# A change to a kernel

A Trainium2 kernel in Tile. Each change is traced through the code before it is run; then its result is given, and at the end why.

## The inputs

From the reference program:

~~~python
D_MODEL = 1024
BATCH = 1
SEQ = 256
DEPTH = 2
N_MIXERS = 2
N_SELF_HEADS = 12
N_MEM_HEADS = 4
HEAD_DIM = 64
SELF_WIDTH = N_SELF_HEADS * HEAD_DIM
MEM_WIDTH = N_MEM_HEADS * HEAD_DIM
MIX_WIDTH = SELF_WIDTH + MEM_WIDTH
N_MEM = 256
D_FF = -(-8 * D_MODEL // (3 * 256)) * 256
FOX_Q_BLOCK = 128
MOBA_BLOCK = 256
MOBA_TOPK = 3
MOBA_Q_CHUNK = 32
N_FOX_LAYERS = (DEPTH + 1) // 2
N_MOBA_LAYERS = DEPTH // 2
FOX_PROJ = 3 * SELF_WIDTH + N_SELF_HEADS + MEM_WIDTH
MOBA_PROJ = 3 * SELF_WIDTH + MEM_WIDTH
NEG = -1e30
RMS_EPS = 1e-6
kernel_name = "hybrid_fox_moba_memory_trunk"
_drawn_inputs = setup_inputs
def setup_inputs(seed: int = 0) -> dict:
    key = jax.random.key(seed)
    ks = jax.random.split(key, 14)
    f32 = jnp.float32
    x = jax.random.normal(ks[0], (BATCH, SEQ, D_MODEL), f32)
    mem = jax.random.normal(ks[1], (BATCH, N_MEM, D_MODEL), f32)
    norm_mix = 1.0 + 0.02 * jax.random.normal(ks[2], (DEPTH, D_MODEL), f32)
    norm_mem = 1.0 + 0.02 * jax.random.normal(ks[3], (DEPTH, D_MODEL), f32)
    norm_ffn = 1.0 + 0.02 * jax.random.normal(ks[4], (DEPTH, D_MODEL), f32)
    norm_final = 1.0 + 0.02 * jax.random.normal(ks[5], (D_MODEL,), f32)
    w_in_fox = jax.random.normal(ks[6], (N_FOX_LAYERS, D_MODEL, FOX_PROJ), f32) * D_MODEL ** -0.5
    b_fgate = jax.random.uniform(ks[7], (N_FOX_LAYERS, N_SELF_HEADS), f32, 1.0, 4.0)
    w_in_moba = jax.random.normal(ks[8], (N_MOBA_LAYERS, D_MODEL, MOBA_PROJ), f32) * D_MODEL ** -0.5
    w_mem_kv = jax.random.normal(ks[9], (DEPTH, D_MODEL, 2 * MEM_WIDTH), f32) * D_MODEL ** -0.5
    w_out = jax.random.normal(ks[10], (DEPTH, MIX_WIDTH, D_MODEL), f32) * MIX_WIDTH ** -0.5
    w_gate_up = jax.random.normal(ks[11], (DEPTH, D_MODEL, 2 * D_FF), f32) * D_MODEL ** -0.5
    w_down = jax.random.normal(ks[12], (DEPTH, D_FF, D_MODEL), f32) * D_FF ** -0.5
    return {"x": x, "mem": mem, "norm_mix": norm_mix, "norm_mem": norm_mem,
            "norm_ffn": norm_ffn, "norm_final": norm_final, "w_in_fox": w_in_fox,
            "b_fgate": b_fgate, "w_in_moba": w_in_moba, "w_mem_kv": w_mem_kv,
            "w_out": w_out, "w_gate_up": w_gate_up, "w_down": w_down}
def setup_inputs(seed=0):
    import zlib
    import numpy as np
    out = dict(_drawn_inputs(seed))
    spreads = {}
    factors = {'norm_mix': 3.76, 'norm_mem': 8.0, 'norm_ffn': 2.828, 'norm_final': 2.701}
    for name, (base, spread) in spreads.items():
        noise = np.random.default_rng([zlib.crc32(name.encode()), seed]).standard_normal(out[name].shape)
        drawn = base * np.exp(spread * noise) if base else spread * noise
        out[name] = __import__('jax').numpy.asarray(drawn.astype(out[name].dtype))
    for name, factor in factors.items():
        out[name] = (out[name] * factor).astype(out[name].dtype)
    return out
~~~

## The kernel

This version passes the check below.

~~~python
from contextlib import ExitStack, nullcontext
import numpy as np
import concourse.bass as bass
import concourse.tile as tile
from concourse import mybir
from concourse._compat import with_exitstack
F32 = mybir.dt.float32
F32R = mybir.dt.float32r
BF16 = mybir.dt.bfloat16
AF = mybir.ActivationFunctionType
ALU = mybir.AluOpType
AX = mybir.AxisListType
PE, DVE, ACT, POOL, SP = (getattr(mybir.EngineType, e) for e in ("PE", "DVE", "Activation", "Pool", "SP"))
P = 128
D = 1024
S = 256
NT = S // P
KD = D // P
H = 12
HM = 4
DH = 64
SW = H * DH
MW = HM * DH
DFF = 2816
FC = 256
NFC = DFF // FC
NEG = -1e30
EPS = 1e-6
UNIT = 2048
HALF = UNIT // 2
HEAD = 384
RAW = 2 * (S + SW + H)
WORK_BUFS = 7
PAIR_BUFS = 3
WARM = 12
FACTORS_AT = 2
MEM_AHEAD = 3
MEM_AT = (1, 1)
GATE_PARTS = 3
IDLE = ((7, 2, 2), (3, 2, 2))
IDLE_MEM = (1, 1)
SOFTMAX_STEPS = (2, 3)
TURN_STEPS = 2
URGENT = 75
def _slopes():
    return (2.0 ** (-8.0 * np.arange(1, H + 1, dtype=np.float32) / np.float32(H))).astype(np.float32)
def _constants():
    i = np.arange(P)
    ident = np.eye(P, dtype=np.float32)
    prefix = np.concatenate(
        [np.where(i[:, None] <= i[None, :], -1.0, 0.0), np.full((P, P), -1.0)], axis=1
    ).astype(np.float32)
    dist = i[:, None] + P - np.arange(2 * P)[None, :]
    mask = np.where(dist < 0, NEG, 0.0).astype(np.float32)
    dist = np.where(dist < 0, 3e38, dist).astype(np.float32)
    return [ident, prefix, mask, dist]
class Plan:
    def __init__(self, a):
        self.shapes, self.blocks, self.U = [], [], {}
        U = self.U
        xT = np.ascontiguousarray(a["x"][0].T)
        memT = np.ascontiguousarray(a["mem"][0].T)
        for i in range(2):
            w = a["w_in_fox"][0] if i == 0 else a["w_in_moba"][0]
            nv = SW + (H if i == 0 else 0)
            U["vf", i] = []
            for u in range(4):
                cols = w[:, 2 * SW:2 * SW + nv]
                if i == 0:
                    cols = np.concatenate([xT, cols], axis=1)
                U["vf", i].append(self.unit([cols], 2 * u, 2, 0, cols.shape[1]))
            for g in range(3):
                if g == MEM_AT[i]:
                    if i == 0:
                        U["memT", 0] = self.unit([memT], 0, KD, 0, S)
                        self.mkv(a, 0)
                    U["qm", i] = self.unit([w], 0, KD, 2 * SW + nv, MW)
                U["qk", i, g] = [self.unit([w[:, :SW], w[:, SW:]], 4 * u, 4, g * 2 * P, 2 * P) for u in range(2)]
            U["out", i] = [self.unit([a["w_out"][i]], 2 * j, 2, 0, D) for j in (3, 0, 1, 2)]
            U["gu", i], U["dn", i] = {}, {}
            wgu = a["w_gate_up"][i]
            for c in range(NFC):
                U["gu", i][c, 0] = self.gate_up(wgu, 2 * c)
                if c == NFC - 1:
                    U["gu", i][c, 1] = self.gate_up(wgu, 2 * c + 1)
                if c > 0:
                    U["dn", i][c - 1] = self.unit([a["w_down"][i]], 2 * (c - 1), 2, 0, D)
                if c < NFC - 1:
                    U["gu", i][c, 1] = self.gate_up(wgu, 2 * c + 1)
            U["dn", i][NFC - 1] = self.unit([a["w_down"][i]], 2 * (NFC - 1), 2, 0, D)
            if i == 0:
                U["memT", 1] = self.unit([memT], 0, KD, 0, S)
                self.mkv(a, 1)
    def mkv(self, a, i):
        self.U["mkv", i] = [self.unit([a["w_mem_kv"][i]], 4 * u, 4, 0, 2 * MW) for u in range(2)]
    def gate_up(self, w, f):
        w = w.reshape(KD, P, 2, DFF // P, P)[:, :, :, f]
        self.blocks.append(w.transpose(1, 2, 0, 3).reshape(-1))
        self.shapes.append((2 * KD, 1, P))
        return len(self.shapes) - 1
    def unit(self, ws, k0, nk, c0, n):
        parts = [w[k0 * P:(k0 + nk) * P, c0:c0 + n].reshape(nk, P, n) for w in ws]
        self.blocks.append(np.stack(parts, axis=2).transpose(1, 0, 2, 3).reshape(-1))
        self.shapes.append((nk, len(ws), n))
        return len(self.shapes) - 1
@with_exitstack
def trunk(ctx: ExitStack, tc: tile.TileContext, plan, stream, x, gains, norm_final, square, mem, out):
    nc = tc.nc
    cp = ctx.enter_context(tc.tile_pool(name="const", bufs=1))
    wp = ctx.enter_context(tc.tile_pool(name="weights", bufs=4))
    ap = ctx.enter_context(tc.tile_pool(name="acts", bufs=2))
    sp = ctx.enter_context(tc.tile_pool(name="small", bufs=4))
    dp = ctx.enter_context(tc.tile_pool(name="dram", bufs=1, space=bass.MemoryType.DRAM))
    pp = ctx.enter_context(tc.tile_pool(name="psum", bufs=8, space=bass.MemoryType.PSUM))
    gT = cp.tile([P, KD, 6], F32, name="gT")
    nc.scalar.dma_start(gT.rearrange("p k j -> p (k j)"), gains)
    sq = cp.tile([P, square.shape[1]], F32, name="sq")
    h = [cp.tile([P, D], F32, name=f"h{t}") for t in range(NT)]
    ident = sq[:, 0:P]
    prefix = sq[:, P:3 * P]
    mask = sq[:, 3 * P:5 * P]
    dist = sq[:, 5 * P:7 * P]
    slopes = _slopes()
    bfg = sq[:, 7 * P:7 * P + H]
    minus_half = cp.tile([P, 1], F32, name="minus_half")
    nc.gpsimd.memset(minus_half, -0.5)
    mem_t = [ap.tile([P, 2, 512], F32, tag="probs", name=f"mem{t}", bufs=3).rearrange("p a s -> p (a s)") for t in range(NT)]
    def load_x():
        for t in range(NT):
            nc.sync.dma_start(h[t], x[0, t * P:(t + 1) * P, :])
        nc.sync.dma_start(sq, square)
    def bank(name):
        return Bank(pp.tile([P, 512], F32, tag="bank", name=name))
    class Bank:
        def __init__(self, t):
            self.t, self.fresh = t, True
        def mm(self, o, lhsT, rhs, stop=False):
            nc.tensor.matmul(o, lhsT, rhs, start=self.fresh, stop=stop, skip_group_check=True)
            self.fresh = False
    U = plan.U
    raw_only = {U["memT", 0], U["memT", 1]}
    halves = [(i, j * (sh[0] // 2), sh[0] // 2) for i, sh in enumerate(plan.shapes) if i not in raw_only for j in range(2)]
    starts = np.concatenate([[0], np.cumsum([P * int(np.prod(sh)) for sh in plan.shapes])])
    ready, raws, counts = {}, {}, [0, 0]
    AHEAD, FETCH = 5, 3
    ahead = [AHEAD]
    def fetch():
        i = counts[0]
        if i == U["mkv", 0][1]:
            for t in range(NT):
                nc.sync.dma_start(mem_t[t], mem[0, t * P:(t + 1) * P, :])
        sh = plan.shapes[i]
        n = int(np.prod(sh))
        raw = wp.tile([P, RAW], F32, tag="raw", name=f"raw{i}", bufs=4)
        raws[i] = raw[:, :n].rearrange("p (a b c) -> p a b c", a=sh[0], b=sh[1])
        src = stream[int(starts[i]):int(starts[i + 1])].rearrange("(p c) -> p c", p=P)
        cuts = [0, n // 2, n] if i == 0 else [0, n]
        for c0, c1 in zip(cuts, cuts[1:]):
            yield lambda c0=c0, c1=c1: nc.sync.dma_start(raw[:, c0:c1], src[:, c0:c1])
        counts[0] += 1
    def fetch_to(n):
        while counts[0] < min(len(plan.shapes), n):
            for f in fetch():
                f()
    def split():
        i, k0, nk = halves[counts[1]]
        fetch_to(i + 1 + FETCH)
        sh = plan.shapes[i][1:]
        with_x = i in U["vf", 0]
        if with_x:
            sh = (1, sh[1] - S)
        n = nk * sh[0] * sh[1]
        hi = wp.tile([P, HALF], F32R, tag="hi", name=f"hi{i}_{k0}", bufs=7)
        lo = wp.tile([P, HALF], F32R, tag="lo", name=f"lo{i}_{k0}", bufs=7)
        src = raws[i][:, k0, 0, S:] if with_x else raws[i][:, k0:k0 + nk].rearrange("p a b c -> p (a b c)")
        for c0, c1 in ((0, HEAD), (HEAD, n)) if counts[1] == 0 else ((0, n),):
            nc.scalar.activation(hi[:, c0:c1], src[:, c0:c1], AF.Copy)
            if with_x and c0 == 0:
                split_first(i, k0)
            nc.vector.tensor_sub(lo[:, c0:c1], src[:, c0:c1], hi[:, c0:c1].bitcast(F32))
        hv, lv = (v[:, :n].rearrange("p (a b c) -> p a b c", a=nk, b=sh[0]) for v in (hi, lo))
        for kk in range(nk):
            ready[i, k0 + kk] = (hv[:, kk], lv[:, kk], counts[1])
        counts[1] += 1
    def weights(i, kk):
        while (i, kk) not in ready:
            split()
        while counts[1] < min(len(halves), ready[i, kk][2] + 1 + ahead[0]):
            split()
        return ready[i, kk][:2]
    def split_ps(hi, lo, ps, scale=None):
        if scale is None:
            nc.scalar.activation(hi, ps, AF.Copy)
            nc.vector.tensor_sub(lo, ps, hi.bitcast(F32))
        else:
            nc.scalar.activation(hi, ps, AF.Identity, scale=scale)
            nc.vector.scalar_tensor_tensor(lo, ps, scale, hi.bitcast(F32), op0=ALU.mult, op1=ALU.subtract)
    def mean_square(src, name):
        junk = ap.tile([P, D], BF16, tag="work", name=f"junk_{name}", bufs=WORK_BUFS)
        ms = sp.tile([P, 1], F32, tag="ms", name=f"ms_{name}")
        nc.scalar.activation(junk[:, :src.shape[-1]], src, AF.Square, scale=D ** -0.5, accum_out=ms)
        return ms
    def factor(src, name):
        ms = mean_square(src, name)
        return inverse_root(ms, EPS, name)
    powers = []
    def inverse_root(ms, more, name):
        me = sp.tile([P, 1], F32, tag="me", name=f"me_{name}")
        nc.vector.tensor_scalar_add(me, ms, more)
        rs = sp.tile([P, 1], F32, tag="rs", name=f"rs_{name}", bufs=8)
        powers.append(nc.gpsimd.tensor_tensor(rs, me, minus_half, op=ALU.pow).ins)
        return rs
    def spread(rs, name, scales, tag):
        b = bank(f"rsb_ps_{name}")
        for t in range(NT):
            b.mm(b.t[:, t * P:(t + 1) * P], rs[t].to_broadcast([P, P]), ident, stop=True)
        n = len(scales)
        r = ap.tile([P, n, S], F32, tag=f"rsb_{tag}", name=f"rsb_{name}", bufs=1)
        for j, v in enumerate(scales):
            nc.scalar.activation(r[:, j, :], b.t[:, :S], AF.Copy, scale=v)
        return r
    def xposed(name):
        xs = ap.tile([P, KD, 2, S], F32R, tag="x", name=f"x_{name}", bufs=2)
        return xs[:, :, 0, :], xs[:, :, 1, :], xs
    def transpose_x(src, t, half, banks):
        for j in range(4):
            b = banks[2 * half + j // 2]
            k = half * 4 + j
            nc.tensor.transpose(b.t[:, (j % 2) * S + t * P:(j % 2) * S + (t + 1) * P], src[:, k * P:(k + 1) * P], ident)
    def split_t(half, gain, dst, banks):
        for j in range(4):
            b = banks[2 * half + j // 2]
            k = half * 4 + j
            split_ps(dst[0][:, k, :], dst[1][:, k, :], b.t[:, (j % 2) * S:(j % 2 + 1) * S], gT[:, k, gain:gain + 1])
    def split_x(i, gain, dst, ks=range(KD)):
        fetch_to(i + 1)
        for k in ks:
            split_ps(dst[0][:, k, :], dst[1][:, k, :], raws[i][:, k, 0, :], gT[:, k, gain:gain + 1])
    x0 = xposed("x0")
    def split_first(i, kk):
        k = 2 * U["vf", 0].index(i) + kk
        split_ps(x0[0][:, k, :], x0[1][:, k, :], raws[i][:, kk, 0, :S], gT[:, k, 0:1])
    def tok(xs, k, t):
        return xs[0][:, k, t * P:(t + 1) * P], xs[1][:, k, t * P:(t + 1) * P]
    def prod(b, o, st, mv, stop):
        b.mm(o, st[0], mv[0])
        b.mm(o, st[1], mv[0])
        b.mm(o, st[0], mv[1], stop=stop)
    vsb = [cp.tile([P, H, DH], F32, name=f"v{t}") for t in range(NT)]
    fd = dp.tile([H, S], F32, name="fd")
    fk = cp.tile([P, H, S], F32, name="fk")
    mks = [cp.tile([P, 2, 2 * S], F32R, name=f"mk{p}") for p in range(HM // 2)]
    mvs = [cp.tile([P, HM, DH], F32, name=f"mv{t}") for t in range(NT)]
    HOME = [slice(a * DH, (a + 1) * DH) for a in range(2)]
    def no_lo(dst):
        for a in range(2):
            nc.gpsimd.memset(dst[HOME[1 - a], a, S:].bitcast(F32), 0.0)
    rs_mem = []
    rsb_mem = []
    def mem_kv(i):
        xs = xposed(f"mem{i}")
        split_x(U["memT", i], 2 + i, xs, range(MEM_AHEAD))
        yield
        kb, vb = bank(f"mk_ps{i}"), bank(f"mv_ps{i}")
        for u in range(2):
            for kk in range(4):
                wh, wl = weights(U["mkv", i][u], kk)
                k = 4 * u + kk
                mv_ = (xs[0][:, k, :], xs[1][:, k, :])
                if k + MEM_AHEAD < KD:
                    split_x(U["memT", i], 2 + i, xs, (k + MEM_AHEAD,))
                for p in range(HM // 2):
                    c = slice(p * P, (p + 1) * P)
                    prod(kb, kb.t[:, p * S:(p + 1) * S], (wh[:, 0, c], wl[:, 0, c]), mv_, k == KD - 1)
                for t in range(NT):
                    c = slice(MW, 2 * MW)
                    prod(vb, vb.t[:, t * S:(t + 1) * S], tok(xs, k, t), (wh[:, 0, c], wl[:, 0, c]), k == KD - 1)
                if kk % 2 and k < KD - 1:
                    yield
        if i == 0:
            rsb_mem.append(spread(rs_mem, "mem", (1.0,), "mem")[:, 0, :])
        mk = ap.tile([P, HM // 2, S], F32, tag="work", name=f"mk{i}", bufs=WORK_BUFS)
        nc.vector.tensor_mul(mk, kb.t.rearrange("p (a s) -> p a s", a=2), rsb_mem[0].unsqueeze(1).to_broadcast([P, 2, S]))
        for p in range(HM // 2):
            split_keys(mks[p], mk[:, p])
        for t in range(NT):
            nc.scalar.activation(mvs[t][:, :, 0:DH], vb.t[:, t * S:(t + 1) * S].rearrange("p (a d) -> p a d", d=DH),
                                 AF.Copy, scale=rs_mem[t])
        yield
    ENG = (nc.gpsimd, nc.vector)
    def split_queries(dst, q):
        for a in range(2):
            nc.scalar.activation(dst[HOME[a], a], q[HOME[a]], AF.Copy)
        for a in range(2):
            r = ENG[a].tensor_sub(dst[HOME[1 - a], a], q[HOME[a]], dst[HOME[a], a].bitcast(F32))
        return r
    def split_keys(dst, k):
        for a in range(2):
            nc.scalar.activation(dst[HOME[a], a, :S], k[HOME[a]], AF.Copy)
            nc.scalar.activation(dst[HOME[1 - a], a, :S], k[HOME[a]], AF.Copy)
        for a in range(2):
            ENG[a].tensor_sub(dst[HOME[a], a, S:], k[HOME[a]], dst[HOME[a], a, :S].bitcast(F32))
    def attend(name, xq, xk, vt, h0, idle, bias, dst, kt):
        causal = bias is not None
        nk = (1, 2) if causal else (2, 2)
        blocks = [(kk, qt) for kk in range(2) for qt in range(NT) if kk < nk[qt]]
        for _ in range(idle):
            yield
        if causal:
            more = bias(h0)
        sb = [bank(f"s_{name}_{a}") for a in range(2)]
        for a in range(2):
            for qt in range(NT):
                o, q = sb[a].t[:, qt * S:(qt + 1) * S], slice(qt * P, (qt + 1) * P)
                sb[a].mm(o, xq[:, a, q], xk[:, a, :S])
                sb[a].mm(o, xq[:, a, q], xk[:, a, S:], stop=True)
        nmax = sp.tile([P, 2, NT], F32, tag="nmax", name=f"nmax_{name}")
        pr = ap.tile([P, 2, 512], F32, tag="probs", name=f"p_{name}", bufs=3)
        with tc.high_priority(offset=URGENT):
            for a in range(2):
                for qt in range(NT):
                    c = slice(qt * S, qt * S + nk[qt] * P)
                    if causal:
                        nc.vector.tensor_tensor_reduce(pr[:, a, c], sb[a].t[:, c], more[qt][:, a], scale=-1.0, scalar=-NEG,
                                                       op0=ALU.add, op1=ALU.min, accum_out=nmax[:, a, qt:qt + 1])
                    else:
                        nc.vector.tensor_reduce(nmax[:, a, qt:qt + 1], sb[a].t[:, c], axis=AX.X, op=ALU.max, negate=True)
            total = sp.tile([P, 2, NT], F32, tag="total", name=f"total_{name}")
            rc = sp.tile([P, 2, NT], F32, tag="rc", name=f"rc_{name}")
            for a in range(2):
                for qt in range(NT):
                    c, j = slice(qt * S, qt * S + nk[qt] * P), slice(qt, qt + 1)
                    src, scale = (pr[:, a, c], -1.0) if causal else (sb[a].t[:, c], 1.0)
                    nc.scalar.activation(pr[:, a, c], src, AF.Exp, bias=nmax[:, a, j], scale=scale, accum_out=total[:, a, j])
                nc.vector.reciprocal(rc[:, a], total[:, a])
                for qt in range(NT):
                    c = slice(qt * S, qt * S + nk[qt] * P)
                    nc.vector.tensor_scalar_mul(pr[:, a, c], pr[:, a, c], rc[:, a, qt:qt + 1])
        for _ in range(SOFTMAX_STEPS[causal]):
            yield
        tb = [bank(f"pT_{name}_{a}") for a in range(2)]
        for a in range(2):
            for n, (kk, qt) in enumerate(blocks):
                c = qt * S + kk * P
                nc.tensor.transpose(tb[a].t[:, n * P:(n + 1) * P], pr[:, a, c:c + P], ident)
        pT = ap.tile([P, 2, 512], F32, tag="probs", name=f"pT_{name}", bufs=3)
        width = len(blocks) * P
        with tc.high_priority(offset=URGENT):
            nc.scalar.activation(pT[:, 0, :width], tb[0].t[:, :width], AF.Copy)
            nc.vector.tensor_copy(pT[:, 1, :width], tb[1].t[:, :width])
        for _ in range(TURN_STEPS):
            yield
        ob = bank(f"o_{name}")
        for a in range(2):
            ob.fresh = True
            o = ob.t[a * DH:(a + 1) * DH, :]
            ob.mm(o[:, :S], vt[0][:, h0 + a, :], pT[:, a, :S])
            ob.mm(o[:, 2 * S - width:S], vt[1][:, h0 + a, :], pT[:, a, S:width], stop=True)
        with tc.high_priority(offset=URGENT):
            split_ps(dst[0][:, kt, :], dst[1][:, kt, :], ob.t[:, :S])
        yield
    def wake_exp(src):
        one = sp.tile([P, 1], F32, tag="one", name="one", bufs=1)
        nc.scalar.activation(one, src, AF.Exp, scale=0.0)
    active = []
    mem_done = {}
    def step():
        for g in list(active):
            if next(g, "end") == "end":
                active.remove(g)
    def mixer(i, xs, rs):
        w0 = SW // 2
        nv = SW + (H if i == 0 else 0)
        cols = [(0, w0), (w0, nv - w0)]
        vb = [[bank(f"v_ps{i}{t}{c}") for c in range(2)] for t in range(NT)]
        def v_tile(k, t):
            wh, wl = weights(U["vf", i][k // 2], k % 2)
            for c in range(2):
                cs = slice(cols[c][0], cols[c][0] + cols[c][1])
                prod(vb[t][c], vb[t][c].t[:, :cols[c][1]], tok(xs, k, t), (wh[:, 0, cs], wl[:, 0, cs]), k == KD - 1)
        with tc.manual_schedule(engines={ACT, DVE}) if i == 0 else nullcontext():
            order = [(k, t) for k in range(KD) for t in range(NT)]
            if i == 1:
                order.sort(key=lambda kt: (kt[0] // 4, kt[1], kt[0]))
            for k, t in order:
                if i == 0:
                    ahead[0] = min(AHEAD, KD + 1 - k)
                v_tile(k, t)
                if i == 0 and (k, t) == (FACTORS_AT, 1):
                    rs.extend(factor(h[t_], f"x0{t_}") for t_ in range(NT))
            if i == 0:
                z = sp.tile([P, NT, H], F32, tag="z", name="z", bufs=1)
                for t in range(NT):
                    nc.vector.scalar_tensor_tensor(z[:, t], vb[t][1].t[:, w0:w0 + H], rs[t], bfg, op0=ALU.mult, op1=ALU.add)
            for t in range(NT):
                for c in range(2):
                    dst = vsb[t][:, 6 * c:6 * c + 6, 0:DH]
                    src = vb[t][c].t[:, :w0].rearrange("p (a d) -> p a d", d=DH)
                    if c == 0:
                        nc.scalar.activation(dst, src, AF.Copy, scale=rs[t])
                    else:
                        nc.vector.tensor_scalar_mul(dst, src, rs[t])
            if i == 0:
                na = sp.tile([P, NT, H], F32, tag="na", name="na", bufs=1)
                nc.vector.scalar_tensor_tensor(na, z, -1.0, z, op0=ALU.mult, op1=ALU.min)
                e = sp.tile([P, NT, H], F32, tag="e", name="e", bufs=1)
                nc.scalar.activation(e, na, AF.Exp)
                l = sp.tile([P, NT, H], F32, tag="l", name="l", bufs=1)
                nc.scalar.activation(l, e, AF.Ln, bias=1.0)
                lf = cp.tile([P, NT, H], F32, name="lf")
                nc.vector.scalar_tensor_tensor(lf, z, 0.0, l, op0=ALU.min, op1=ALU.subtract)
        ahead[0] = AHEAD
        if i == 0:
            fq = cp.tile([P, NT, H], F32, name="fq")
        def gate_sums():
            yield
            fb = bank("F_ps")
            fb.mm(fb.t[:H, 0:S], lf[:, 0], prefix)
            fb.mm(fb.t[:H, P:S], lf[:, 1], prefix[:, 0:P], stop=True)
            fr = ap.tile([P, 2, S], F32, tag="work", name="fr", bufs=WORK_BUFS)[:H, 0]
            nc.vector.tensor_copy(fr, fb.t[:H, :S])
            nc.sync.dma_start(fd, fr)
            gb = bank("Fq_ps")
            for t in range(NT):
                for u in range(t + 1):
                    gb.mm(gb.t[:, t * H:(t + 1) * H], prefix[:, (t - u) * P:(t - u + 1) * P], lf[:, u], stop=u == t)
            nc.scalar.activation(fq.rearrange("p t h -> p (t h)"), gb.t[:, :NT * H], AF.Copy)
            wake_exp(fq[:, 0, 0:1])
            yield
            yield
            for g in range(GATE_PARTS):
                hs = slice(g * (H // GATE_PARTS), (g + 1) * (H // GATE_PARTS))
                nc.sync.dma_start(fk[:, hs], fd[hs].unsqueeze(0).to_broadcast([P, H // GATE_PARTS, S]))
        def bias(h0):
            b = fk[:, h0:h0 + 2]
            if i == 1:
                return b[:, :, P:], b
            b0 = ap.tile([P, 2, P], F32, tag="bias", name=f"bias{h0}", bufs=1)
            for a in range(2):
                for t, o in ((0, b0), (1, b)):
                    with tc.issue_after(mem_done[i]):
                        nc.vector.scalar_tensor_tensor(o[:, a], b[:, a, :(t + 1) * P], fq[:, t, h0 + a:h0 + a + 1],
                                                       mask[:, P - t * P:], op0=ALU.subtract, op1=ALU.add)
            return b0, b
        if i == 1:
            wake_exp(vsb[1][:, 0, 0:1])
        hT = xposed(f"hT{i}")
        rsb = None
        def memory_heads():
            if i == 0:
                g = mem_kv(0)
                next(g)
                for j in range(4):
                    next(g)
                    step()
            qb = bank(f"qm_ps{i}")
            for k in range(KD):
                wh, wl = weights(U["qm", i], k)
                for p in range(HM // 2):
                    c = slice(p * P, (p + 1) * P)
                    prod(qb, qb.t[:, p * S:(p + 1) * S], (wh[:, 0, c], wl[:, 0, c]), (xs[0][:, k, :], xs[1][:, k, :]), k == KD - 1)
                if k == 3:
                    step()
            qm = ap.tile([P, 2, S], F32, tag="work", name=f"qm{i}", bufs=WORK_BUFS)
            nc.vector.tensor_mul(qm, qb.t.rearrange("p (a s) -> p a s", a=2), rsb[:, 0:1, :].to_broadcast([P, 2, S]))
            for p in range(HM // 2):
                xq = ap.tile([P, 2, S], F32R, tag="work", name=f"xqm{i}{p}", bufs=WORK_BUFS)
                mem_done[i] = split_queries(xq, qm[:, p]).ins
                active.append(attend(f"m{i}{p}", xq, mks[p], mvs, 2 * p, IDLE_MEM[i] + p, None, hT, 6 + p))
        with tc.manual_schedule(engines={DVE, ACT}) if i == 0 else nullcontext():
            for g in range(3):
                if g == MEM_AT[i]:
                    memory_heads()
                kb = [bank(f"qk_ps{i}{2 * g + a}") for a in range(2)]
                for k in range(KD):
                    wh, wl = weights(U["qk", i, g][k // 4], k % 4)
                    for a in range(2):
                        for s in range(2):
                            c = slice(a * P, (a + 1) * P)
                            prod(kb[a], kb[a].t[:, s * S:(s + 1) * S], (wh[:, s, c], wl[:, s, c]),
                                 (xs[0][:, k, :], xs[1][:, k, :]), k == KD - 1)
                    if k % 2:
                        step()
                if i == g == 0:
                    rs_mem.extend(factor(mem_t[t], f"mem{t}") for t in range(NT))
                if g == 0:
                    rsb = spread(rs, f"x{i}", (DH ** -0.5, 1.0), "x")
                    if i == 0:
                        active.append(gate_sums())
                for a in range(2):
                    p = 2 * g + a
                    qk = ap.tile([P, 2, S], F32, tag="work", name=f"qk{i}{p}", bufs=WORK_BUFS)
                    nc.vector.tensor_mul(qk.rearrange("p a s -> p (a s)"), kb[a].t, rsb.rearrange("p a s -> p (a s)"))
                    xq = ap.tile([P, 2, S], F32R, tag="work", name=f"xq{i}{p}", bufs=WORK_BUFS)
                    xk = ap.tile([P, 2, 2 * S], F32R, tag="pair", name=f"xk{i}{p}", bufs=PAIR_BUFS)
                    no_lo(xk)
                    split_queries(xq, qk[:, 0])
                    split_keys(xk, qk[:, 1])
                    idle = a + IDLE[i][g]
                    active.append(attend(f"s{i}{p}", xq, xk, vsb, 2 * p, idle, bias, hT, p))
            acc = [[bank(f"o_acc{i}{t}{c}") for c in range(2)] for t in range(NT)]
            def o_item(n, j, kk, t, halves=(0, 1)):
                k = 2 * j + kk
                wh, wl = weights(U["out", i][n], kk)
                for c in halves:
                    cs = slice(c * 512, (c + 1) * 512)
                    prod(acc[t][c], acc[t][c].t, tok(hT, k, t), (wh[:, 0, cs], wl[:, 0, cs]), n == 3 and kk == 1)
            for n, j in enumerate((3, 0, 1)):
                for kk in range(2):
                    step()
                    for t in range(NT):
                        o_item(n, j, kk, t)
            while active:
                step()
        xs2 = xposed(f"ffn{i}")
        banks = [bank(f"xT_f{i}{n}") for n in range(4)]
        for c in range(2):
            for t in range(NT):
                for kk in range(2):
                    o_item(3, 2, kk, t, (c,))
                residual(acc[t], t, (c,))
                if (c, t) == (0, 1):
                    transpose_x(h[0], 0, 0, banks)
                if (c, t) == (1, 0):
                    transpose_x(h[1], 1, 0, banks)
                    split_t(0, 4 + i, xs2, banks)
        transpose_x(h[0], 0, 1, banks)
        def late():
            transpose_x(h[1], 1, 1, banks)
            split_t(1, 4 + i, xs2, banks)
            return [factor(h[t], f"f{i}{t}") for t in range(NT)]
        return xs2, late
    def residual(acc, t, halves=(0, 1), rs=None):
        for c in halves:
            cs = slice(c * 512, (c + 1) * 512)
            if rs is None:
                nc.vector.tensor_add(h[t][:, cs], acc[c].t, h[t][:, cs])
            else:
                nc.vector.scalar_tensor_tensor(h[t][:, cs], acc[c].t, rs, h[t][:, cs], op0=ALU.mult, op1=ALU.add)
    def ffn(i, xs, late):
        acc = [[bank(f"d_acc{i}{t}{c}") for c in range(2)] for t in range(NT)]
        rs = []
        rsb = []
        operands = {}
        def gu(c, kk):
            b = [bank(f"gu{i}_{c}{kk}_{s}") for s in range(2)]
            first = (c, kk) == (0, 0)
            ks = (range(4), range(4, KD)) if first else (range(KD),)
            for n, (ks, s) in enumerate((ks_, s_) for ks_ in ks for s_ in range(2)):
                for k in ks:
                    b[s].mm(b[s].t[:, :S], weights(U["gu", i][c, kk], KD * s + k)[1][:, 0], xs[2][:, k, 0])
                for k in ks:
                    b[s].mm(b[s].t, weights(U["gu", i][c, kk], KD * s + k)[0][:, 0],
                            xs[2][:, k].rearrange("p a s -> p (a s)"), stop=k == KD - 1)
                    if first and n == k == 0:
                        rs.extend(late())
            if first:
                rsb.append(spread(rs, f"f{i}", (1.0,), "f")[:, 0])
            if kk == 0:
                operands[c] = ap.tile([P, 2, 2, S], F32R, tag="pair", name=f"h{i}_{c}", bufs=PAIR_BUFS)
            dst = operands[c][:, kk]
            gate, up = (ap.tile([P, 2, S], F32, tag="work", name=f"{n}{i}_{c}{kk}", bufs=WORK_BUFS) for n in ("gate", "up"))
            for s, v in enumerate((gate, up)):
                nc.scalar.activation(v[:, 1], b[s].t[:, S:], AF.Copy)
                nc.vector.tensor_add(v[:, 0], b[s].t[:, :S], v[:, 1])
                if s == 0:
                    nc.vector.tensor_mul(v[:, 0], v[:, 0], rsb[0])
                    nc.scalar.activation(v[:, 1], v[:, 0], AF.Silu)
            nc.vector.tensor_mul(up[:, 1], up[:, 0], gate[:, 1])
            split_ps(dst[:, 0], dst[:, 1], up[:, 1])
        def dn(c, kk, t, halves=(0, 1)):
            wh, wl = weights(U["dn", i][c], kk)
            ts = slice(t * P, (t + 1) * P)
            for n in halves:
                cs = slice(n * 512, (n + 1) * 512)
                prod(acc[t][n], acc[t][n].t, (operands[c][:, kk, 0, ts], operands[c][:, kk, 1, ts]), (wh[:, 0, cs], wl[:, 0, cs]),
                     c == NFC - 1 and kk == 1)
        for c in range(NFC):
            gu(c, 0)
            if (i, c) == (0, 0):
                for j in range(H):
                    with tc.issue_after(powers[-1]):
                        nc.gpsimd.tensor_scalar(fk[:, j], dist, -float(slopes[j]), NEG, op0=ALU.mult, op1=ALU.max)
            if 0 < c < NFC - 1:
                for kk in range(2):
                    for t in range(NT):
                        dn(c - 1, kk, t)
            gu(c, 1)
        prev, last = NFC - 2, NFC - 1
        for t, half in ((0, 0), (0, 1), (1, 0)):
            for kk in range(2):
                dn(prev, kk, t, (half,))
        if i == 1:
            with tc.manual_schedule(engines={PE, DVE, ACT, POOL, SP}):
                finish(acc, rs, operands[last], dn)
            return
        for kk in range(2):
            dn(last, kk, 0)
        residual(acc[0], 0, rs=rs[0])
        for kk in range(2):
            dn(prev, kk, 1, (1,))
        for n in range(2):
            for kk in range(2):
                dn(last, kk, 1, (n,))
            residual(acc[1], 1, (n,), rs[1])
    def finish(acc, rs, hT, dn):
        c = NFC - 1
        oo = wp.tile([P, RAW], F32, tag="raw", name="o", bufs=4)
        o = [oo[:, t * D:(t + 1) * D] for t in range(NT)]
        first, second = slice(0, 512), slice(512, D)
        ms = []
        for n, cs in enumerate((first, second)):
            for kk in range(2):
                dn(c, kk, 0, (n,))
            residual(acc[0], 0, (n,), rs[0])
            ms.append(mean_square(h[0][:, cs], f"f0{n}"))
            nc.vector.tensor_mul(o[0][:, cs], h[0][:, cs], gfin[:, cs])
        more = sp.tile([P, 1], F32, tag="more", name="more0")
        nc.vector.tensor_scalar_add(more, ms[0], EPS)
        rf = inverse_root(ms[1], more, "f0")
        for kk in range(2):
            dn(c, kk, 1, (0,))
        residual(acc[1], 1, (0,), rs[1])
        ms = mean_square(h[1][:, first], "f10")
        nc.vector.tensor_mul(o[1][:, first], h[1][:, first], gfin[:, first])
        for kk in range(2):
            dn(c - 1, kk, 1, (1,))
        residual(acc[1], 1, (1,), rs[1])
        for cs in (first, second):
            nc.scalar.activation(o[0][:, cs], o[0][:, cs], AF.Copy, scale=rf)
        nc.sync.dma_start(out[0, 0:P, :], o[0])
        more = sp.tile([P, 1], F32, tag="more", name="more1")
        nc.vector.tensor_scalar_add(more, ms, EPS)
        for c0 in (512, 768):
            e, cs = bank(f"last{c0}"), slice(c0, c0 + FC)
            for kk in range(2):
                wh, wl = weights(U["dn", 1][c], kk)
                prod(e, e.t[:, :FC], (hT[:, kk, 0, P:], hT[:, kk, 1, P:]), (wh[:, 0, cs], wl[:, 0, cs]), kk == 1)
            nc.vector.scalar_tensor_tensor(h[1][:, cs], e.t[:, :FC], rs[1], h[1][:, cs], op0=ALU.mult, op1=ALU.add)
        junk = ap.tile([P, 512], F32, tag="work", name="junk_f11", bufs=WORK_BUFS)
        me = sp.tile([P, 1], F32, tag="me", name="me_f1")
        nc.vector.tensor_tensor_reduce(junk, h[1][:, second], h[1][:, second], scale=1.0 / D, scalar=more,
                                       op0=ALU.mult, op1=ALU.add, accum_out=me)
        rf = sp.tile([P, 1], F32, tag="rs", name="rs_f1", bufs=8)
        nc.gpsimd.tensor_tensor(rf, me, minus_half, op=ALU.pow)
        nc.vector.scalar_tensor_tensor(o[1][:, second], h[1][:, second], rf, gfin[:, second], op0=ALU.mult, op1=ALU.mult)
        nc.scalar.activation(o[1][:, first], o[1][:, first], AF.Copy, scale=rf)
        nc.sync.dma_start(out[0, P:S, second], o[1][:, second])
        nc.scalar.dma_start(out[0, P:S, first], o[1][:, first])
    woken = sp.tile([P, 1], F32, tag="woken", name="woken", bufs=1)
    nc.scalar.activation(woken, minus_half, AF.Copy)
    fetch_to(4)
    load_x()
    with tc.manual_schedule(engines={PE, SP}):
        warm = ap.tile([P, 512], BF16, tag="work", name="warm", bufs=WORK_BUFS)
        nc.gpsimd.memset(warm, 0.0)
        for mk in mks:
            no_lo(mk)
        wb = bank("warm_ps")
        for _ in range(WARM):
            wb.mm(wb.t, warm[:, :P], warm, stop=True)
        xs = x0
        rs = []
        for i in range(2):
            xs2, rs2 = mixer(i, xs, rs)
            if i == 1:
                gfin = wp.tile([P, RAW], F32, tag="raw", name="gfin", bufs=4)[:, :D]
                nc.sync.dma_start(gfin, norm_final.rearrange("(o d) -> o d", o=1).to_broadcast([P, D]))
            ffn(i, xs2, rs2)
            if i == 0:
                g = mem_kv(1)
                next(g)
                next(g)
                next(g)
                xs = xposed("x1")
                banks = [bank(f"xT_x{n}") for n in range(4)]
                for half in range(2):
                    for t in range(NT):
                        transpose_x(h[t], t, half, banks)
                    split_t(half, 1, xs, banks)
                rs = [factor(h[t], f"x1{t}") for t in range(NT)]
                for _ in g:
                    pass
def kernel(**inputs):
    import concourse.bacc as bacc
    from concourse.bass_utils import run_bass_kernel_spmd
    a = {name: np.asarray(v) for name, v in inputs.items()}
    plan = Plan(a)
    square = np.concatenate(_constants() + [np.repeat(a["b_fgate"], P, axis=0)], axis=1)
    gains = np.concatenate([a["norm_mix"], a["norm_mem"], a["norm_ffn"]])
    gains = gains.reshape(6, KD, P).transpose(2, 1, 0).reshape(P, KD * 6)
    arrays = {
        "stream": np.concatenate(plan.blocks), "x": a["x"], "gains": gains,
        "norm_final": a["norm_final"], "square": square, "mem": a["mem"],
    }
    arrays = {f"in_{name}": np.ascontiguousarray(v) for name, v in arrays.items()}
    nc = bacc.Bacc("TRN2", target_bir_lowering=False, num_devices=1)
    args = [nc.dram_tensor(name, v.shape, mybir.dt.from_np(v.dtype), kind="ExternalInput").ap() for name, v in arrays.items()]
    args.append(nc.dram_tensor("out_0", (1, S, D), F32, kind="ExternalOutput").ap())
    with tile.TileContext(nc) as tc:
        trunk(tc, plan, *args)
    r = run_bass_kernel_spmd(nc, [arrays], core_ids=[0])
    return r.results[0]["out_0"]
~~~

## The check

Each version is built for the chip and then run in the instruction-level simulator with its race detector on. The run must end, and the outputs must be finite and agree with the reference within bounds. A version can fail by a data race, a semaphore race, a deadlock, NaN or inf, wrong values, a read of memory that it has not written, or a refusal by the build. The simulator fills memory that was never written with NaN and refuses most reads of bytes that still belong to an earlier tile. Tile gives a tile its slot at its first write; tiles of one tag take their slots in the order in which the code first writes them, while other ready work may be reordered; a deadlock over slots is found when the kernel is built. The race detector takes semaphore waits and drains, with what follows from them, as order. Queue order serves between TensorE's matmuls and transposes, except in the row-tile case below; on another engine it does not order a compute instruction's write after an earlier compute instruction's read, whatever the distance. It also counts as data races, when nothing orders them, two engines on one PSUM bank and 32-partition quadrant, reads included; two matmuls from different row tiles of one tiling mode into one bank and quadrant; and two Pool instructions in which different Q7 cores both read or both write the same 16 partitions, the cores being counted from each operand's start partition. A wait on an engine's compute instruction covers its earlier compute instructions. Most reads of SBUF or PSUM bytes last written under another tensor's name are refused, padding included.

## Change 1, to the kernel above

~~~diff
--- before.py
+++ after.py
@@ -124,7 +124,7 @@
     bfg = sq[:, 7 * P:7 * P + H]
     minus_half = cp.tile([P, 1], F32, name="minus_half")
     nc.gpsimd.memset(minus_half, -0.5)
-    mem_t = [ap.tile([P, 2, 512], F32, tag="probs", name=f"mem{t}", bufs=3).rearrange("p a s -> p (a s)") for t in range(NT)]
+    mem_t = [ap.tile([P, 2, 512], F32, tag="probs", name=f"mem{t}", bufs=4).rearrange("p a s -> p (a s)") for t in range(NT)]
     def load_x():
         for t in range(NT):
             nc.sync.dma_start(h[t], x[0, t * P:(t + 1) * P, :])
@@ -304,10 +304,11 @@
         causal = bias is not None
         nk = (1, 2) if causal else (2, 2)
         blocks = [(kk, qt) for kk in range(2) for qt in range(NT) if kk < nk[qt]]
-        for _ in range(idle):
+        for _ in range(idle - 1):
             yield
         if causal:
             more = bias(h0)
+        yield
         sb = [bank(f"s_{name}_{a}") for a in range(2)]
         for a in range(2):
             for qt in range(NT):
@@ -315,7 +316,7 @@
                 sb[a].mm(o, xq[:, a, q], xk[:, a, :S])
                 sb[a].mm(o, xq[:, a, q], xk[:, a, S:], stop=True)
         nmax = sp.tile([P, 2, NT], F32, tag="nmax", name=f"nmax_{name}")
-        pr = ap.tile([P, 2, 512], F32, tag="probs", name=f"p_{name}", bufs=3)
+        pr = ap.tile([P, 2, 512], F32, tag="probs", name=f"p_{name}", bufs=4)
         with tc.high_priority(offset=URGENT):
             for a in range(2):
                 for qt in range(NT):
@@ -332,18 +333,21 @@
                     c, j = slice(qt * S, qt * S + nk[qt] * P), slice(qt, qt + 1)
                     src, scale = (pr[:, a, c], -1.0) if causal else (sb[a].t[:, c], 1.0)
                     nc.scalar.activation(pr[:, a, c], src, AF.Exp, bias=nmax[:, a, j], scale=scale, accum_out=total[:, a, j])
+        yield
+        with tc.high_priority(offset=URGENT):
+            for a in range(2):
                 nc.vector.reciprocal(rc[:, a], total[:, a])
                 for qt in range(NT):
                     c = slice(qt * S, qt * S + nk[qt] * P)
                     nc.vector.tensor_scalar_mul(pr[:, a, c], pr[:, a, c], rc[:, a, qt:qt + 1])
-        for _ in range(SOFTMAX_STEPS[causal]):
+        for _ in range(SOFTMAX_STEPS[causal] - 1):
             yield
         tb = [bank(f"pT_{name}_{a}") for a in range(2)]
         for a in range(2):
             for n, (kk, qt) in enumerate(blocks):
                 c = qt * S + kk * P
                 nc.tensor.transpose(tb[a].t[:, n * P:(n + 1) * P], pr[:, a, c:c + P], ident)
-        pT = ap.tile([P, 2, 512], F32, tag="probs", name=f"pT_{name}", bufs=3)
+        pT = ap.tile([P, 2, 512], F32, tag="probs", name=f"pT_{name}", bufs=4)
         width = len(blocks) * P
         with tc.high_priority(offset=URGENT):
             nc.scalar.activation(pT[:, 0, :width], tb[0].t[:, :width], AF.Copy)
@@ -467,10 +471,10 @@
                 xq = ap.tile([P, 2, S], F32R, tag="work", name=f"xqm{i}{p}", bufs=WORK_BUFS)
                 mem_done[i] = split_queries(xq, qm[:, p]).ins
                 active.append(attend(f"m{i}{p}", xq, mks[p], mvs, 2 * p, IDLE_MEM[i] + p, None, hT, 6 + p))
-        with tc.manual_schedule(engines={DVE, ACT}) if i == 0 else nullcontext():
-            for g in range(3):
-                if g == MEM_AT[i]:
-                    memory_heads()
+        for g in range(3):
+            if g == MEM_AT[i]:
+                memory_heads()
+            with tc.manual_schedule(engines={ACT, DVE}) if g >= MEM_AT[i] and i == 0 else nullcontext():
                 kb = [bank(f"qk_ps{i}{2 * g + a}") for a in range(2)]
                 for k in range(KD):
                     wh, wl = weights(U["qk", i, g][k // 4], k % 4)
@@ -498,6 +502,7 @@
                     split_keys(xk, qk[:, 1])
                     idle = a + IDLE[i][g]
                     active.append(attend(f"s{i}{p}", xq, xk, vsb, 2 * p, idle, bias, hT, p))
+        with tc.manual_schedule(engines={ACT, DVE}) if i == 0 else nullcontext():
             acc = [[bank(f"o_acc{i}{t}{c}") for c in range(2)] for t in range(NT)]
             def o_item(n, j, kk, t, halves=(0, 1)):
                 k = 2 * j + kk
@@ -555,7 +560,7 @@
                     if first and n == k == 0:
                         rs.extend(late())
             if first:
-                rsb.append(spread(rs, f"f{i}", (1.0,), "f")[:, 0])
+                rsb.append(spread(rs, f"f{i}", (1.0,), "x")[:, 0])
             if kk == 0:
                 operands[c] = ap.tile([P, 2, 2, S], F32R, tag="pair", name=f"h{i}_{c}", bufs=PAIR_BUFS)
             dst = operands[c][:, kk]
~~~

### Trace

1. The hunks, in order.
 - `mem_t`, `pr` and `pT`: tag "probs" goes from bufs 3 to 4, with 4096 B per partition per slot.
 - `attend`: `range(idle - 1)`, then `bias(h0)`, then a `yield`. The bias is built one step earlier (tag "bias", bufs=1, and `fk` in place).
 - `attend`: a `yield` between the Exp loop and the reciprocal/multiply loop, with a second `high_priority` block. `SOFTMAX_STEPS[causal] - 1` yields follow.
 - `mixer`: the manual schedule of ACT and DVE at i = 0 now covers only g = 1 and 2 and the output part. Group g = 0 and `memory_heads()` are outside it.
 - `ffn`: `spread` of the FFN factor uses tag "rsb_x" instead of "rsb_f".

2. Space, in bytes per partition padded to 32.
 - Const: gT 192, sq 908*4 = 3632 → 3648, h 8192, minus_half 32, v 6144, fk 12288, mk 8192, mv 2048, lf 96, fq 96. Sum 40928.
 - Weights: raw 2072*4 = 8288, times 4 = 33152; hi and lo 7*4096 each = 57344. Sum 90496.
 - Acts: work 7*2048 = 14336, x 2*16384 = 32768, probs 4*4096 = 16384, pair 3*4096 = 12288, bias 1024, rsb_x 2048, rsb_mem 1024. Sum 79872.
 - Small: ms, me, nmax, total, rc and more at 128 each = 768; rs 256; z, na, e, l 384; one and woken 64. Sum 1472.
 - Total 212768. The Trainium skill's SBUF page gives 224 KiB less 16 KiB of descriptor scratch, or 212992. By that figure the version fits by at most 224 bytes. With "rsb_f" kept it would be 213792 and would not fit, so the tag merge pays for the fourth slot. The margin is thin, and any reserve of the builder beyond the scratch is not printed.

3. The merged tag "rsb_x", one slot. Could a later spread overwrite a live one? First writes run rsb_x0, rsb_f0, rsb_x1, rsb_f1. rsb_x0 is last read by `nc.vector.tensor_mul(qk...)` at g = 2, before `ffn(0)`. rsb_f0 is last read in `gu(10, 1)`, before mixer 1's spread. rsb_x1 is last read at g = 2 of layer 1. No two lives overlap in code, and Tile makes each first write wait for the release. The [P,1,S] tile reads back only its own 1 KiB, through `[:, 0]`, after ACT writes all of it.

4. Step numbering at i = 0. After g = 0, `gate_sums`, s0 (idle 7) and s1 (idle 8) are appended. `memory_heads` makes steps 1-4 in its loop and step 5 at `k == 3`; then m0 (idle 1) and m1 (idle 2) are appended. The g = 1 loop makes steps 6-9, then s2 (2) and s3 (3); g = 2 makes 10-13, then s4 (2) and s5 (3).

5. Does the earlier bias look up `mem_done[0]` before it exists, or `fk` before its load? s0's bias runs in its 7th call, step 7. `mem_done[i]` is set after step 5. `gate_sums` issues the `fk` DMAs in its fourth call, step 4. Both precede it, and the returned instruction is `ENG[1]`'s, a DVE one, the same engine as the bias.

6. The bias tile has one slot, and now lives across a yield. If a second bias were coded between one head's bias and its `tensor_tensor_reduce`, in-order DVE would block for ever.
 - s0: bias 7, scores 8. s1: bias 8, scores 9.
 - s2: bias 11, scores 12. s3: bias 12, scores 13.
 - s4: bias 15, scores 16. s5: bias 16, scores 17.
 In steps 8, 12 and 16 the earlier head stands first in `active`, so its reads are coded before the next head's write. Layer 1 returns `fk` views and has no bias tile.

7. idle = 1 (m0): `range(0)`, then one yield, so scores come in call 2 as formerly. All score and transpose calls keep their places: 1 + (2-1) and 1 + (3-1) yields after Exp equal the old 2 and 3. No yield falls inside a `with`.

8. Slots of "probs" with the normalisation one step later. Can a first write wait for a transpose whose normalisation is later on DVE?
 - mem0 and mem1 are released by `factor(mem_t[t])` at the end of g = 0.
 - Step 7: pr_m0. Step 8: pr_s0, m0 normalised, pr_m1. Step 9: s0 normalised, pr_s1 (four held), m0 transposed, which releases pr_m0 for pT_m0; m1 normalised.
 - Step 10: s1 normalised, m1 transposed, pT_m1 takes pr_m1's slot. Step 11: s0 transposed, pT_s0 takes pr_s0's; m0's product frees pT_m0. Step 12: s1 transposed, pT_s1; m1's product frees pT_m1; pr_s2 finds room.
 - Last: pr_s5 at 17, normalised 18, transposed 20, product 22, with at most four held.
 Each first write finds a slot from earlier code alone. Layer 1 has the same pattern: scores m0 3, s0 and m1 4, s1 5, s2 8, s3 9.

9. Small tags nmax, total and rc have four slots. total now lives to the next step: m0, s0, m1 in step 8; m0 is done there, and s0 is done before s1's write in step 9. At most three are held. rc's tile is made before the yield but gets its slot at `reciprocal`, and is fully read in the same step.

10. Group g = 0 and `memory_heads` are freed from manual order. Could the scheduler deadlock or break a dependency? PE stays under the outer `manual_schedule(engines={PE, SP})`, tags are still first written in code order, and no instruction depends on a later one. Dependencies on `fd`, `fk`, `mks` and `rs` come from Tile's access tracking, not from ACT/DVE order. During steps 1-5 only `gate_sums` does work; the attends are idle. The bias edge to `mem_done` points backward.

11. PSUM. No new bank is taken; sb is last read by Exp (memory heads) or by the reduce (causal), both before the new yield, so bank lives do not grow. Names used later (`acc`, `o_item`, `rsb`) are bound before use in the new nesting.

12. Pool. Its instructions are unchanged, though their timing may shift. Half-tile writes to partitions 64-127 in `no_lo` and `split_queries` both start at 64, so the cores agree.

13. Values: the same operations on the same operands, with the in-place `fk` update once per head pair before its read.

14. Weighing. The riskiest new access is the first write of s1's bias into the single slot in step 8, closed by s0's reads coded ahead of it in that step. What remains is the thin space margin, which closes on the printed sizes. A pass is the forecast, with a refusal for space the main alternative.

Verdict before the run: it passes the check (chance of passing: 82 in 100).

### Result

The version passed the check.

## Why change 1 passed

A near version deadlocked:

~~~text
DeadlockException: Deadlock detected!
Tile xk05_1301 (needed by I-1302, InstMemset from kernel.py::257) is waiting for a slot of tag 'pair' of pool 'acts' (bufs=3); all of that tag's slots are held by xk02_1010, xk03_1026, xk04_1285.
Tile pT_m00_998 (needed by I-1000, InstTensorCopy from kernel.py::354) is waiting for a slot of tag 'probs' of pool 'acts' (bufs=3); all of that tag's slots are held by p_m01_919, p_s00_886, p_s01_977.
Tile raw19_1217 (needed by I-1218, InstDMACopy from kernel.py::159) is waiting for a slot of tag 'raw' of pool 'weights' (bufs=4); all of that tag's slots are held by raw15_716, raw16_790, raw17_930, raw18_1091.
[cut]
~~~

From that version to this one:

~~~diff
--- before.py
+++ after.py
@@ -125,5 +125,5 @@
     minus_half = cp.tile([P, 1], F32, name="minus_half")
     nc.gpsimd.memset(minus_half, -0.5)
-    mem_t = [ap.tile([P, 2, 512], F32, tag="probs", name=f"mem{t}", bufs=3).rearrange("p a s -> p (a s)") for t in range(NT)]
+    mem_t = [ap.tile([P, 2, 512], F32, tag="probs", name=f"mem{t}", bufs=4).rearrange("p a s -> p (a s)") for t in range(NT)]
     def load_x():
         for t in range(NT):
@@ -317,5 +317,5 @@
                 sb[a].mm(o, xq[:, a, q], xk[:, a, S:], stop=True)
         nmax = sp.tile([P, 2, NT], F32, tag="nmax", name=f"nmax_{name}")
-        pr = ap.tile([P, 2, 512], F32, tag="probs", name=f"p_{name}", bufs=3)
+        pr = ap.tile([P, 2, 512], F32, tag="probs", name=f"p_{name}", bufs=4)
         with tc.high_priority(offset=URGENT):
             for a in range(2):
@@ -348,5 +348,5 @@
                 c = qt * S + kk * P
                 nc.tensor.transpose(tb[a].t[:, n * P:(n + 1) * P], pr[:, a, c:c + P], ident)
-        pT = ap.tile([P, 2, 512], F32, tag="probs", name=f"pT_{name}", bufs=3)
+        pT = ap.tile([P, 2, 512], F32, tag="probs", name=f"pT_{name}", bufs=4)
         width = len(blocks) * P
         with tc.high_priority(offset=URGENT):
@@ -561,5 +561,5 @@
                         rs.extend(late())
             if first:
-                rsb.append(spread(rs, f"f{i}", (1.0,), "f")[:, 0])
+                rsb.append(spread(rs, f"f{i}", (1.0,), "x")[:, 0])
             if kk == 0:
                 operands[c] = ap.tile([P, 2, 2, S], F32R, tag="pair", name=f"h{i}_{c}", bufs=PAIR_BUFS)
~~~

The likeliest break is tag "probs". Moving `nc.vector.reciprocal(rc[:, a], total[:, a])` and the multiply behind a new `yield` keeps each `pr` unfinished one step longer.

In step 9 `active` runs s0, s1, m0, m1. By then p_m00, p_s00 and p_m01 hold slots, and s1 writes p_s01 before m0 writes `pT`.

With `bufs=3`, p_s01 takes the slot that m0's transposes free. The message then shows pT_m00 (InstTensorCopy) waiting while p_m01, p_s00 and p_s01 hold all three. On DVE, in code order under `manual_schedule`, `nc.vector.tensor_copy(pT[:, 1, :width], ...)` stands before m1's normalisation, and p_m01 is freed only by transposes that follow that normalisation: a cycle. The message names tile and holders; the DVE half is read from the code. The waits on xk05 and raw19 are likely downstream.

`bufs=4` lets p_s01 take a fourth slot, so pT_m00 gets p_m00's. In the first kernel three sufficed, likely because m1 was normalised in step 8, leaving only TensorE transposes to free p_m01.

The slot costs 4096 bytes; merging "rsb_f" into "rsb_x" saves 1024, leaving 212768 of about 208 KiB. Unmerged, the sum is 213792 (not run).

The deciding rule, slots granted at first write, is Tile's, applied when the kernel is built.

On a chip. No chip run of this version is shown, and a pass in the simulator leaves that open.

The trace in hindsight. The forecast was right. Step 8 decided it: "pr_s1 (four held), m0 transposed, which releases pr_m0 for pT_m0" is exactly the place where the three-slot version stopped. It did not play out three slots.

Recounted: steps 1-5 precede the k loop of g = 1, scores fall at 7, 8, 8, 9, 12, 13, 16, 17; the space parts 40928, 90496, 79872 and 1472 sum to 212768, within about 208 KiB.

The pass settles step 2's doubt about an unprinted builder reserve, and for the build the single slots of "bias" and "rsb_x". No step rested on left-out lines.

To carry over. When part of a tile's work is moved behind a yield under a manual schedule, list per step who holds each slot of its tag, and check that no first write waits for a slot whose release needs a later instruction on the same engine. If a slot is added, re-add the bytes per partition.
